# A change to a kernel

A Trainium2 kernel in raw Bass. Each change is traced through the code before it is run; then its result is given, and at the end why.

## The inputs

From the reference program:

~~~python
D_MODEL = 1024
BATCH = 1
SEQ = 256
DEPTH = 2
MLA_HEADS = 8
MLA_NOPE = 64
MLA_ROPE = 32
MLA_V = 64
MLA_QK = MLA_NOPE + MLA_ROPE
MLA_Q_RANK = 256
MLA_KV_RANK = 128
ROPE_THETA = 10000.0
Q_BLOCK = 128
MOBA_HEADS = 8
MOBA_HEAD_DIM = 64
MOBA_W = MOBA_HEADS * MOBA_HEAD_DIM
MOBA_BLOCK = 256
MOBA_TOPK = 3
MOBA_Q_CHUNK = 16
S5_GROUP = 16
S5_GROUPS = D_MODEL // S5_GROUP
S5_STATE = 64
S5_CHUNK = 128
DT_MIN = 1e-3
DT_MAX = 1e-1
D_FF = 4 * D_MODEL
EPS = 1e-6
N_EVEN = (DEPTH + 1) // 2
N_ODD = DEPTH // 2
IN_SIZES = [MLA_Q_RANK, MLA_KV_RANK, MLA_ROPE, MOBA_W, MOBA_W, MOBA_W]
IN_COLS = sum(IN_SIZES)
IN_SPLITS = [int(v) for v in np.cumsum(IN_SIZES)[:-1]]
MIX_WIDTH = MLA_HEADS * MLA_V + MOBA_W
DEPTH_2 = 1
D_MIX = D_MODEL
CONV_CH = D_MIX // 2
CONV_GROUPS = 8
CONV_K = 3
N_HEADS = 8
N_KV_HEADS = 2
HEAD_DIM = 64
ATTN_WIDTH = N_HEADS * HEAD_DIM
KV_WIDTH = N_KV_HEADS * HEAD_DIM
IN_WIDTH = 3 * CONV_CH + ATTN_WIDTH + 2 * KV_WIDTH
WINDOW = 128
BLOCK = 128
def setup_inputs(seed=0):
    out = dict(first_inputs(seed))
    for name, value in second_inputs(seed + 1).items():
        if name != "x":
            out[name + "_2"] = value
    return out
def setup_inputs(seed=0):
    import zlib
    import numpy as np
    out = dict(_drawn_inputs(seed))
    spreads = {}
    factors = {'mix_norm_g': 5.642,
     'g_cq': 8.0,
     'g_ckv': 8.0,
     'g_qn_mla': 8.0,
     'g_kn_mla': 8.0,
     'g_qn_moba': 8.0,
     'g_kn_moba': 8.0,
     'lam_re': 64.0,
     'lam_im': 30.368,
     'log_dt': 34.544,
     'b_re': 40.392,
     'b_im': 41.152,
     'c_re': 42.0,
     'c_im': 40.736,
     'b_ada_2': 3.953,
     'norm1_g_2': 2.674,
     'q_norm_g_2': 8.0,
     'k_norm_g_2': 8.0,
     'sinks_2': 200.0,
     'rel_bias_2': 11.591,
     'conv_out_g_2': 102.439,
     'attn_out_g_2': 100.492,
     'norm2_g_2': 30.16,
     'ffn_norm_g': 4.872,
     'peer_wq_2': 3.788,
     'peer_keys_2': 3.868,
     'peer_u_2': 4.853,
     'peer_v_2': 3.876}
    for name, (base, spread) in spreads.items():
        noise = np.random.default_rng([zlib.crc32(name.encode()), seed]).standard_normal(out[name].shape)
        drawn = base * np.exp(spread * noise) if base else spread * noise
        out[name] = jnp.asarray(drawn.astype(out[name].dtype))
    for name, factor in factors.items():
        out[name] = (out[name] * factor).astype(out[name].dtype)
    return out
~~~

## The kernel

This version passes the check below. Parts that the changes do not touch are left out, as marked.

~~~python
import math
from contextlib import ExitStack
import concourse.bass as bass
from concourse import mybir
import numpy as np
ALU = mybir.AluOpType
ACT = mybir.ActivationFunctionType
AX = mybir.AxisListType
F32 = mybir.dt.float32
F32R = mybir.dt.float32r
U32 = mybir.dt.uint32
I32 = mybir.dt.int32
# ... lines 13 to 21 left out
ND = 168
# ... lines 23 to 66 left out
        event = event if isinstance(event, tuple) else (event,)
# ... lines 68 to 99 left out
def build_in(ctx, nc, T, out):
# ... lines 101 to 105 left out
    ps = [ctx.enter_context(nc.psum_tensor(f"ps{i}", [128, 512], F32)) for i in range(8)]
    signals = []
    def sem(name):
        return ctx.enter_context(nc.semaphore(name))
# ... lines 110 to 125 left out
    bank = [signal(f"bank{i}_empty", Bank) for i in range(8)]
    hi_cut = signal("weights_hi")
    ahi_cut = signal("act_hi_cut")
    squared = signal("squared")
    rooted = signal("rooted")
    copied = signal("copied")
# ... lines 132 to 161 left out
    def V(off, *dims, p0=0, p1=128):
        n = 1
        for d in dims:
            n *= d
        ap = ar[p0:p1, off:off + n]
        if len(dims) == 2:
            ap = ap.rearrange("p (a b) -> p a b", a=dims[0])
        elif len(dims) == 3:
            ap = ap.rearrange("p (a b c) -> p a b c", a=dims[0], b=dims[1])
        return ap
# ... lines 172 to 176 left out
    def pb(i, *dims):
        n = 1
        for d in dims:
            n *= d
        ap = ps[i][:, 0:n]
        if len(dims) == 2:
            ap = ap.rearrange("p (a b) -> p a b", a=dims[0])
        elif len(dims) == 3:
            ap = ap.rearrange("p (a b c) -> p a b c", a=dims[0], b=dims[1])
        return ap
# ... lines 187 to 217 left out
    DEEP = (128 * ND, OFF_HN, OFF_HN + 1024, OFF_GB + 1024)
# ... lines 219 to 264 left out
    PROJ, QM, KV, KF, OO = 0, 3904, 5440, 7488, 9024
# ... lines 266 to 270 left out
    qm = V(QM, 2, 768)
    kv = V(KV, 2, 1024)
    q4 = qm.rearrange("p t (h d) -> p t h d", h=8)
    kf4 = V(KF, 2, 8, 96)
# ... lines 275 to 279 left out
    SQ_MOBA, SQ_K, SQ_Q = (SC + 3072, SC + 3584), SC + 3072, SC + 4608
# ... lines 281 to 372 left out
    last_gate = gate_cols[:, 8:16]
# ... lines 374 to 409 left out
    X = V(0, 128, ND)
    hT5 = V(20480, 8, 256)
    QP, SCO = 28672, 24576
    hU = V(SCO, 8, ND)
    row_h = [V(SCO + 2048, 1024), V(SCO + 3072, 1024), V(22528, 1024), V(23552, 1024)]
    row_acc, row_out = row_h, V(0, 8, 256)
    ROW_FIRST = (0, 32, 64, 80, 80 + LAST_ROWS)
    ROW_SUMS = {(24, 0): (0, LAST_ROWS + 16), (48, 0): (1, LAST_ROWS + 48), (60, 0): (2, LAST_ROWS)}
    N_ROWS = ROW_FIRST[4]
    row_g, row_a = [stat(f"rows {n}", N_ROWS) for n in ("gates", "products")]
    row_at = V(OFF_SM + SML["lre"][0], 96)[:, 0:N_ROWS]
# ... lines 421 to 423 left out
    passes = [("u", p) for p in range(N_ROWS)] + [("v", p) for p in range(N_ROWS)]
# ... lines 425 to 463 left out
    def spread_steps():
        n_left, s, emptied, known, late, due, queue = 4 * (64 - N_EARLY // 2), 0, 0, N_EARLY // 2, None, [], []
        n_spread = ND // 4
# ... lines 467 to 501 left out
        yield "late", late, ND
    def sync_program(e):
        e.dma_start(V(OFF_SM, SM_FIRST), T["small"][:, 0:SM_FIRST]).then_inc(small_in, 16)
        e.wait_ge(x_in[0], 16)
        for i, (_, source, _, _) in enumerate(plan):
# ... lines 507 to 511 left out
            if i == first_v - NRAW:
                e.wait_ge(*copied["u input"])
                e.dma_start(raw(first_v), plan[first_v][1]).then_inc(raw_place(first_v)[1], 16)
            if first_v < i < first_v + NRAW:
                e.wait_ge(*mm_done["spread", ND // 4 - NRAW + i - first_v])
# ... lines 517 to 526 left out
    def tensor_program(e):
# ... lines 528 to 604 left out
        def lin_tok(name, n, banks, ready, *use, ks=range(8), order=range(8)):
            for k in ks:
# ... lines 607 to 611 left out
                for t in range(2):
                    at_t = slice(t * 128, (t + 1) * 128)
# ... lines 614 to 616 left out
        def lin_tok_by_tiles(name, n, banks, ready, *use, order, between):
            yield from lin_tok(name, n, banks, ready, *use, ks=order[:4], order=order)
            yield from between
            pieces = []
            for t in range(2):
                at_t = slice(t * 128, (t + 1) * 128)
# ... lines 623 to 674 left out
        def heads_T(src, nh, d, rows, *key):
            for b in range((nh + 3) // 4):
                bk = head_bank(*key, b)
                if b == 0:
                    e.wait_ge(*scaled["heads", rows])
                bank[bk].take(e, "heads", key, b)
                for k in range(min(4, nh - 4 * b)):
                    o = (4 * b + k) * d
                    ins = e.transpose(ps[bk][0:d, k * 128:(k + 1) * 128], src[:, o:o + d], ident)
                ins.then_inc(*turned("heads", key, b))
                yield
        def mla_prep():
# ... lines 687 to 693 left out
            for t in range(2):
                yield from heads_T(V(KF + 768 * t, 768), 8, 96, "mla k", "mla", "k", t)
            for t in range(2):
                yield from heads_T(V(QM + 768 * t, 768), 8, 96, "mla q", "mla", "q", t)
        def moba_prep():
            for which in (1, 0):
                for t in range(2):
                    yield from heads_T(moba_rows(which, t), 8, 64, ("moba", which, t), "moba", which, t)
        def attention(name, att, ready):
            def scores(u):
# ... lines 704 to 709 left out
                if c["bias"] is None:
                    if u == 0:
                        e.wait_ge(*copied["mask"])
# ... lines 713 to 724 left out
            def values(u):
# ... lines 726 to 729 left out
                for h in range(2):
                    for kb in range(nk):
                        ins = mm(ps[bk][64 * h:64 * h + 64, 0:128], c["v"][h][kb], att.p(u)[:, h * nk + kb, :],
                                 kb == 0, kb == nk - 1)
                ins.then_inc(*mm_done(name, "values", u))
            yield from att_steps(att, (0, scores), (4, turn), (6, values))
        def ready0(u):
            if u == 0:
                e.wait_ge(*bank[head_bank("mla", "q", 1, 1)]["heads", ("mla", "q", 1), 1])
            if u == 8:
                e.wait_ge(*bank[7]["heads", ("moba", 0, 1), 1])
# ... lines 741 to 754 left out
        def down_last(name, j, side):
# ... lines 756 to 762 left out
            for t in range(2):
                at_t = slice(t * 128, (t + 1) * 128)
# ... lines 765 to 778 left out
        def down(name, units, layer, ada=None, side=iter(())):
            for j in range(units // 2):
# ... lines 781 to 784 left out
                for m in range(2):
                    for hf in range(2):
# ... lines 787 to 789 left out
                        for t in range(2):
                            if j == 0 and m == 0:
                                bank[2 + 2 * t + hf].take(e, name)
                            at_t = slice(t * 128, (t + 1) * 128)
# ... lines 794 to 851 left out
        def s5(values):
# ... lines 853 to 878 left out
            def out(b):
# ... lines 880 to 885 left out
                halves = [slice(64 * g, 64 * g + 64) for g in range(2)]
# ... lines 887 to 939 left out
        def conv(ready):
            for j in range(6):
                for m in range(2):
                    yield from lin_T("w_conv", 6 + j % 2, m, ready, "conv", j)
                yield
        def window():
# ... lines 946 to 954 left out
            def ready(u):
                if u < 2:
                    e.wait_ge(*bank[head_bank("window", "q", u, 0, 0)]["heads", ("window", "q", u, 0), 0])
                    e.wait_ge(*bank[head_bank("window", "k", u, 0)]["heads", ("window", "k", u), 0])
                elif 4 <= u < 6:
                    t = u - 4
                    e.wait_ge(*bank[head_bank("window", "q", t, 1, 0)]["heads", ("window", "q", t, 1), 0])
                if u == 0:
                    e.wait_ge(*win_p["bias"])
            yield from attention("window", window_att, ready)
        def group_rms(c, at_row):
# ... lines 966 to 972 left out
            e.wait_ge(*squared["group", c])
# ... lines 974 to 1018 left out
        def u_unit(j, m):
# ... lines 1020 to 1025 left out
            elif u == U_COPY:
                e.wait_ge(*copied["u input"])
# ... lines 1028 to 1031 left out
            for k in range(8):
                ins = mm(pb(j % 2, 2, ND)[:, m, :], w[:, k, :], src[:, k, 0:ND], k == 0, k == 7)
# ... lines 1034 to 1037 left out
        def rows_of_h():
# ... lines 1039 to 1047 left out
            e.wait_ge(*copied["part input"])
# ... lines 1049 to 1060 left out
                ins.then_inc(*mm_done("rows", n))
        def row_sum(g, at, k):
            n, o = ROW_FIRST[g + 1] - ROW_FIRST[g], 2 * ND + at
            if k == 0:
                e.wait_ge(*rows_v["pass", nth["v", ROW_FIRST[g + 1] - 1]])
            mm(ps[k][:, o:o + n], row_acc[g][:, 128 * k:128 * k + 128],
               (sm("i32"), sm("i32"), part_sum, last_sum)[g], False, False)
        def row_sums(g, at):
            for k in range(8):
                row_sum(g, at, k)
        def down_T(name):
            for j in range(63):
                hi, both_parts = HQ[j % 4][0], HQB[:, j % 4]
                for m in range(2):
                    first = j == 0 and m == 0
                    if (j, m) in ROW_SUMS:
                        row_sums(*ROW_SUMS[j, m])
                    for hf in range(2):
                        h, l = chunk(name)
                        if m == 0 and hf == 0:
                            e.wait_ge(*alo_cut[name, j])
                        for b in ((0, 2, 3, 1) if first else range(4)):
                            k, cols = 4 * hf + b, slice(128 * b, 128 * b + 128)
                            if first:
                                bank[k].take(e, name)
                            mm(pb(k, 2, ND), h[:, cols], both_parts[:, m, :, 0:ND], first, False)
                            ins = mm(pb(k, 2, ND)[:, 0, :], l[:, cols], hi[:, m, 0:ND], False, False)
                        ins.then_inc(*w_used())
            down_T_last(name)
        def down_T_last(name):
            hi, both_parts = HQ[63 % 4][0], HQB[:, 63 % 4]
            e.wait_ge(*alo_cut[name, 63])
            pieces = []
            def piece(i):
                while len(pieces) <= i:
                    pieces.append(chunk(name))
                return pieces[i]
            for hf in range(2):
                for b in range(4):
                    k, cols = 4 * hf + b, slice(128 * b, 128 * b + 128)
                    for m in range(2):
                        h, l = piece(2 * m + hf)
                        mm(pb(k, 2, ND)[:, 0, :], l[:, cols], hi[:, m, 0:ND], False, False)
                        ins = mm(pb(k, 2, ND), h[:, cols], both_parts[:, m, :, 0:ND], False, m == 1)
                        if m == 0:
                            row_sum(3, 0, k)
                    ins.then_inc(*mm_done("down bank", k))
        def back_to_tokens():
            for hf in range(2):
# ... lines 1110 to 1115 stand in the diff
                        ins = e.transpose(ps[bk][:, 128 * kk:128 * kk + 128],
                                          row_out[:, 4 * hf + kk, 128 * t:128 * t + 128], ident)
                    ins.then_inc(*mm_done("out", t, hf))
        e.wait_ge(*filled["zeros"])
        zeros = proj[:, 0, 0:128]
        for _ in range(9):
            mm(pb(2, 4, 128)[:, 0, :], zeros, zeros, True, True)
        e.wait_ge(*got_small)
        turn_x(0, 0, lambda t: e.wait_ge(x_in[t], 16))
        turn_x(0, 1, lambda t: None)
        keep_busy(8, 2, ident)
        in_ready = x_ready(0)
        run(lin_tok("w_in0", 512, (0, 1), in_ready, "in", 0))
        e.wait_ge(*got_rest)
        side = rank_norms()
        weave(lin_tok("w_in1", 512, (2, 3), in_ready, "in", 1), side)
        run(side)
        rank_matmuls()
        side = mla_prep()
        weave(lin_tok("w_in2", 512, (6, 7), in_ready, "in", 2), side)
        weave(lin_tok("w_in3", 416, (0, 1), in_ready, "in", 3), side)
        run(side)
        steps = mixer0()
        def mixed0(k):
            e.wait_ge(*bank[4]["mixer0", 2 * k])
            e.wait_ge(*bank[5]["mixer0", 2 * k + 1])
        def turn_half():
            for _ in range(4):
                yield
            turn_x(1, 0, lambda t: e.wait_ge(*bank[t]["w_o", 0]))
            yield
        first = lin_tok("w_o", 512, (0, 1), mixed0, "w_o", 0)
        for n, _ in enumerate(steps):
            if n >= mla_moba.n + N_STAGES - 1 - 8 - N_DRAIN:
                next(first)
        run(first)
        weave(lin_tok("w_o", 512, (2, 3), mixed0, "w_o", 1), turn_half())
        ffn(0, s5_tables(), lambda: turn_x(1, 1, lambda t: e.wait_ge(*bank[2 + t]["w_o", 1])))
        values = lin_tok("w_glu", 512, (0, 1), glu_ready, "glu_values", 0, ks=range(6))
        s5(values)
        glu(values)
        ffn(1, between=lambda: turn_x(3, 1, lambda t: e.wait_ge(*glu_v["added", 1, t])))
        norm(4)
        h_ready = norm_ready(4)
        run(lin_tok("w_qkv", 512, (0, 1), h_ready, "qkv", 0))
        run(lin_tok("w_qkv", 256, (2, 3), h_ready, "qkv", 1))
        gens = {c: group_rms(c, 3072 + 256 * c if c < 4 else 9216 + 256 * c) for c in (0, 2, 4, 6)}
        side = abreast(window(), groups(gens))
        weave(conv(h_ready), side)
# ... lines 1165 to 1206 left out
    def vector_program(e):
# ... lines 1208 to 1234 left out
        def mean_square(s):
            ss = stat(f"norm{s}", 3)[:, 0:2]
            e.wait_ge(*squared["norm", s])
# ... lines 1238 to 1247 left out
        def half_mean(s, tiles):
            ss = stat(f"norm{s}", 5)[:, 2 + tiles.start:2 + tiles.stop]
            e.wait_ge(*squared["norm", s, "half"])
# ... lines 1251 to 1276 left out
        def rank_norms():
            s4 = stat("ranks", 4)
            yield
            e.wait_ge(*squared["ranks"])
# ... lines 1281 to 1296 left out
                   ALU.mult).then_inc(bank[4 + t].sem, 1)
        cosv = sm("cos").rearrange("p (t a d) -> p t a d", t=2, a=1)
        sinv = sm("sin").rearrange("p (t a d) -> p t a d", t=2, a=1)
        rtmp = [V(SC + 2048 + 256 * m, 2, 8, 16) for m in range(4)]
        def rope_parts(src, nh):
            return src[:, :, :, 0:16], src[:, :, :, 16:32], [r[:, :, 0:nh, :] for r in rtmp]
        def rope_products(src, nh, name):
            c, s = B(cosv, [128, 2, nh, 16]), B(sinv, [128, 2, nh, 16])
            x1, x2, m = rope_parts(src, nh)
            if name == "q":
                e.wait_ge(*roped["k"])
            tt(m[0], x1, c, ALU.mult)
            tt(m[1], x2, s, ALU.mult)
            tt(m[2], x1, s, ALU.mult)
            tt(m[3], x2, c, ALU.mult).then_inc(*roped(name, "products"))
        def rope_sums(src, nh, name):
            x1, x2, m = rope_parts(src, nh)
            e.wait_ge(*roped[name, "products"])
            tt(x1, m[0], m[1], ALU.subtract)
            tt(x2, m[2], m[3], ALU.add).then_inc(*roped(name))
        def heads_sum(n, d, sq_at, event):
            r = stat(f"heads {event}", n)
            e.wait_ge(*squared["heads", event])
            e.tensor_reduce(r, V(sq_at, n, d), AX.X, ALU.add).then_inc(*stats("heads_sum", event))
            e.wait_ge(*stats["heads_sum", event])
            ts(r, r, 1.0 / d, EPS, ALU.mult, ALU.add).then_inc(*stats("heads_var", event))
        def heads_scale(src, n, d, event):
            r = stat(f"heads {event}", n)
            e.wait_ge(*rooted["heads", event])
            e.reciprocal(r, r).then_inc(*stats("heads_rs", event))
            e.wait_ge(*stats["heads_rs", event])
            tt(src, src, B(r.unsqueeze(2), [128, n, d]), ALU.mult).then_inc(*scaled("heads", event))
        def scale_heads(src, n, d, sq_at, event):
            yield
            heads_sum(n, d, sq_at, event)
            yield
            heads_scale(src, n, d, event)
        def moba_heads(which, t):
            return moba_rows(which, t).rearrange("p (a b) -> p a b", a=8)
        def moba_q():
            e.wait_ge(*bank[1]["in", 0])
            rope_products(kr4, 1, "k")
            rope_sums(kr4, 1, "k")
            for t in range(2):
                heads_sum(8, 64, SQ_MOBA[t], ("moba", 0, t))
            for t in range(2):
                heads_scale(moba_heads(0, t), 8, 64, ("moba", 0, t))
        def prepare():
            e.wait_ge(*bank[5]["uq"])
            rope_products(q4[:, :, :, 64:96], 8, "q")
# ... lines 1347 to 1363 stand in the diff
            for t in range(2):
                yield
                heads_scale(moba_heads(1, t), 8, 64, ("moba", 1, t))
        def attention(name, att):
            def mask(u):
                c = att.units[u]
                K, bk = c["K"], att.bank(u)
                sv, sp, nm = att.s(u), pb(bk, 2, K), att.NM[:, u, :]
                e.wait_ge(*mm_done[name, "scores", u])
                if c["bias"] is None:
                    e.tensor_reduce(nm, sp, AX.X, ALU.max, negate=True).then_inc(*masked(name, u))
                else:
                    if u >= 5:
                        e.wait_ge(*turned[name, u - 5])
                    if u == 0:
                        e.wait_ge(*gains["sinks"])
                    for h in range(2):
                        ins = e.tensor_tensor_reduce(sv[:, h, :], sp[:, h, :], c["bias"][:, h, :], -1.0,
                                                     c["less_sink"][:, h:h + 1], ALU.add, ALU.min, nm[:, h:h + 1])
                    ins.then_inc(bank[bk].sem, 1)
                    e.wait_ge(*bank[bk][name, u])
                    tt(att.SE[:, u, :], c["sink"], nm, ALU.add).then_inc(*masked(name, u))
            def norm(u):
                sv, dn = att.s(u), att.DN[:, u, :]
                if att.units[u]["sink"] is None:
                    e.wait_ge(*bank[att.bank(u)][name, u])
                else:
                    e.wait_ge(*exped[name, u])
                    tt(dn, dn, att.SE[:, u, :], ALU.add).then_inc(*shared(name, "sum", u))
                    e.wait_ge(*shared[name, "sum", u])
                e.reciprocal(dn, dn).then_inc(*shared(name, "inverse", u))
                e.wait_ge(*shared[name, "inverse", u])
                ts(sv[:, 0, :], sv[:, 0, :], dn[:, 0:1], None, ALU.mult)
                ts(sv[:, 1, :], sv[:, 1, :], dn[:, 1:2], None, ALU.mult).then_inc(*shared(name, u))
            def probs(u):
                bk = 2 + u % 2
                if u % 2 == 0 and name == "mixer0":
                    e.wait_ge(*turned[name, u])
                    if u >= 3:
                        e.wait_ge(*mm_done[name, "values", u - 3])
                    e.tensor_copy(att.p(u), pb(bk, att.units[u]["K"] // 64, 128)).then_inc(bank[bk].sem, 1)
            def low_result(u):
                if name == "mixer0":
                    hi, lo = att.units[u]["o"]
                    e.wait_ge(*ahi_cut["mixed0", u])
                    tt(lo, ps[4 + u % 2][:, 0:128], hi.bitcast(F32), ALU.subtract).then_inc(bank[4 + u % 2].sem, 1)
            yield from att_steps(att, (1, mask), (3, norm), (5, probs), (8, low_result))
        def add_to_x(bk, t, j, event, gate=None):
            xs = xr[:, t, 512 * j:512 * (j + 1)]
# ... lines 1413 to 1463 left out
        def ada_end():
# ... lines 1465 to 1467 left out
            tt(last_gate, last_gate, sm("bgate"), ALU.add).then_inc(*ada_v("last gate"))
# ... lines 1469 to 1483 left out
        def ffn(layer, side=iter(())):
# ... lines 1485 to 1523 left out
            half_mean(after, slice(1, 2))
            norm_scale(after, 1)
        def s5_tables():
            t1, t2 = V(TA, 8, 4, 16), V(TB, 8, 4, 16)
            def product(w, r, src, pr, pi):
                q = slice(8 * r, 8 * r + 8)
# ... lines 1530 to 1557 left out
            for r in range(4):
                yield from product(0, r, c5, PCR, PCI)
                yield from product(1, r, b5, PBR, PBI)
# ... lines 1561 to 1575 left out
            def double(k):
                n = 2 ** k
                lo, up = slice(0, n), slice(n, 2 * n)
# ... lines 1579 to 1596 left out
            def double_by_halves(k):
                n = 2 ** k
                lo, up = slice(0, n), slice(n, 2 * n)
                e.wait_ge(*tab_v["turn", k - 1])
                for half in range(2):
                    rows = slice(16 * half, 16 * half + 16)
# ... lines 1603 to 1621 left out
            for k in range(1, 5):
                yield from double(k)
            yield from double_by_halves(5)
# ... lines 1625 to 1629 left out
            for jj in range(4):
                rows = slice(32 * jj, 32 * jj + 32)
# ... lines 1632 to 1637 left out
        def gelu_low(b):
            c = slice(2 * b, 2 * b + 2)
# ... lines 1640 to 1642 left out
        def s5():
# ... lines 1644 to 1668 left out
            def back(b):
                q = slice(8 * b, 8 * b + 8)
# ... lines 1671 to 1725 left out
        def conv():
            ready = None
            for j in range(6):
                for m in range(2):
                    yield from lin_T()
# ... lines 1731 to 1736 left out
        def window():
            def heads(first, n):
                return pj2[:, :, first:first + 64 * n].rearrange("p t (a b) -> p t a b", a=n)
            def scale(n, event):
                r = stat(f"heads {event}", 2 * n)
                e.wait_ge(*rooted["heads", event])
                e.reciprocal(r, r).then_inc(*stats("heads_rs", event))
                e.wait_ge(*stats["heads_rs", event])
                src = heads(0 if n == 8 else 512, n)
                tt(src, src, B(r.rearrange("p (t a) -> p t a", t=2).unsqueeze(3), [128, 2, n, 64]),
                   ALU.mult).then_inc(*scaled("heads", event))
# ... lines 1748 to 1754 left out
            scale(2, "window k")
            yield
            scale(8, "window q")
            for _ in range(5):
                yield
            yield from attention("window", window_att)
# ... lines 1761 to 1790 left out
        def pick(t):
            if t == 0:
                e.wait_ge(*pick_v["gates", 1])
            for m in range(0, 16, 2):
                if m % 4 == 0:
                    e.wait_ge(*bank[score_bank(t, m // 4)]["key_scores", t, m // 4])
                yield from top16([(scs[:, t, i, :], TVa[:, i, :], TIa[:, i, :], TMP[i % 2][:, 0:128])
# ... lines 1798 to 1815 left out
            for h in range(0, 8, 2):
                yield from top16([(CAND[:, i, :], TV[:, i, :], TI[:, i, :], TMP[i % 2][:, 0:N_PAIRS]) for i in (h, h + 1)],
# ... lines 1818 to 1836 left out
            for which, pf, row, op in ((0, PM, "starts", ALU.is_ge), (1, PJf, "iota16", ALU.is_equal)):
                if which == 1:
                    e.wait_ge(*pick_v["split_f", t])
                for q in range(2):
                    r, h4 = slice(64 * q, 64 * q + 64), slice(4 * q, 4 * q + 4)
# ... lines 1842 to 1897 left out
        def row_indices():
            for g in range(2):
                old, s = slice(64 + 32 * g, 96 + 32 * g), slice(32 * g, 32 * g + 32)
                for sg in range(4):
                    new, cols = slice(32 * sg, 32 * sg + 32), slice(32 * sg, 32 * sg + 32)
                    stt(row_a[new, s], RIA[1][old, cols], 128.0, RIA[0][old, cols], ALU.mult, ALU.add)
                    e.tensor_copy(row_g[new, s], RIA[2][old, cols])
            s, last = slice(64, 80), slice(80, N_ROWS)
# ... lines 1906 to 1930 left out
        def row_pass(n):
# ... lines 1932 to 1937 left out
            if kind == "v" and p in ROW_FIRST:
                own = slice(ROW_FIRST[g], ROW_FIRST[g + 1])
# ... lines 1940 to 2018 left out
        for t in range(2):
# ... lines 2020 to 2024 left out
            if t == 0:
                half_mean(5, slice(0, 2))
# ... lines 2027 to 2071 left out
        for k in range(8):
            e.wait_ge(*copied["row_out", k])
            stt(row_out[:, k, 0:ND], pb(k, 2, ND)[:, 0, :], last_gate[:, k:k + 1], row_out[:, k, 0:ND], ALU.mult,
# ... lines 2075 to 2081 left out
    def scalar_program(e):
        at = dict(n=0, cut=0, last=end["peer_wq"] - 1)
        def act(o, a, f, **k):
            return e.activation(o, a, f, **k)
        def copy(o, a):
            return e.activation(o, a, ACT.Copy)
# ... lines 2088 to 2100 left out
        def cut_x(s, ks):
            for k in ks:
                if k % 2 == 0:
                    e.wait_ge(*turned["x", s, k // 2])
                ins = act(HH[:, k, :].rearrange("p (t n) -> p t n", t=2), turned_x(s, k), ACT.Copy,
                          scale=x_gain(s)[:, k:k + 1])
                if k % 2 == 1:
                    ins.then_inc(*ahi_cut("x", s, k // 2))
        def square(s, t, place):
            return act(place, xr[:, t, :], ACT.Square, accum_out=stat(f"norm{s}", 3)[:, t:t + 1])
        def squares(s, ready, places):
# ... lines 2112 to 2114 left out
            ins.then_inc(*squared("norm", s))
        def root(s, t):
            st = stat(f"norm{s}", 5)
            e.wait_ge(*squared["norm", s, t])
            e.wait_ge(*stats["eps" if s < 5 and t == 0 else "norm half", s])
            act(st[:, t:t + 1], st[:, t:t + 1], ACT.Sqrt, bias=st[:, 2 + t:3 + t],
                scale=1.0 / 1024).then_inc(*rooted("norm", s, t))
        def rows_roots(s, scratch, name):
# ... lines 2123 to 2126 left out
            act(V(scratch, 1024), xr[:, 0, :], ACT.Square, accum_out=st[:, 0:1]).then_inc(*squared("norm", s, 0))
            root(s, 0)
            e.wait_ge(*bank[4][name])
            act(V(scratch + 1024, 512), xr[:, 1, 0:512], ACT.Square,
                accum_out=st[:, 3:4]).then_inc(*squared("norm", s, "half"))
            e.wait_ge(*bank[5][name])
            act(V(scratch, 512), xr[:, 1, 512:1024], ACT.Square, accum_out=st[:, 1:2]).then_inc(*squared("norm", s, 1))
            root(s, 1)
        def half_squares(s, half, t, at):
            return act(V(20480 + 512 * (2 * half + t), 512), xr[:, t, 512 * half:512 * half + 512], ACT.Square,
                       accum_out=stat(f"norm{s}", 5)[:, at + t:at + t + 1])
        def norm(s, gain, shift):
# ... lines 2139 to 2142 left out
            for k in range(8):
                if k % 2 == 0:
                    e.wait_ge(*shifted["norm", s, k])
                    copy(HH[:, k, :], hT[:, k, :]).then_inc(*ahi_cut("norm", s, k))
                    act(hT[:, k + 1, :].rearrange("p (t n) -> p t n", t=2), pb(4 + k // 2, 2, 2, 128)[:, 1],
                        ACT.Identity, bias=shift[:, k + 1:k + 2],
                        scale=gain[:, k + 1:k + 2]).then_inc(bank[4 + k // 2].sem, 1)
# ... lines 2150 to 2154 left out
        def lin_tok(done=None, begun=0, cut=0):
            for k in range(begun, 8):
                if k >= cut:
                    chunk()
                if k == 7 and done is not None:
                    done()
                yield
        def lin_T(cut=0):
            for k in range(2):
                if k >= cut:
                    chunk()
                yield
        def in_block(j, cut=0):
            n = in_w[j]
            def done():
                e.wait_ge(w_used.sem, end[f"w_in{j}"])
                if j == 3:
                    copy(ident_r, ident).then_inc(*copied("mask"))
                if j == 0:
                    e.wait_ge(*stats["norm_rs", 0])
                for t in range(2):
                    act(proj[:, t, 512 * j:512 * j + n], pb(in_bank[j] + t, n), ACT.Copy,
                        scale=stat("norm0", 3)[:, t:t + 1]).then_inc(bank[in_bank[j] + t].sem, 1)
            return lin_tok(done, cut=cut)
        def rank_norms():
            s4 = stat("ranks", 4)
            e.wait_ge(*bank[1]["in", 0])
            act(V(SC + 768, 256), proj[:, 0, 0:256], ACT.Square, accum_out=s4[:, 0:1])
            act(V(SC + 1024, 128), proj[:, 0, 256:384], ACT.Square, accum_out=s4[:, 2:3]).then_inc(*squared("ranks", 0))
            e.wait_ge(*squared["ranks", 0])
            act(V(SC + 768, 256), proj[:, 1, 0:256], ACT.Square, accum_out=s4[:, 1:2])
            act(V(SC + 1024, 128), proj[:, 1, 256:384], ACT.Square, accum_out=s4[:, 3:4]).then_inc(*squared("ranks"))
            yield
            e.wait_ge(*stats["ranks_var"])
            act(s4, s4, ACT.Sqrt).then_inc(*rooted("ranks"))
            yield
            yield
            yield
        def rank_rows():
            for hf in range(2):
                e.wait_ge(*mm_done["ukv", hf])
                for t in range(2):
                    bk = 6 * t + hf
                    copy(kv[:, t, hf * 512:(hf + 1) * 512], pb(bk, 512)).then_inc(bank[bk].sem, 1)
            s5_angles()
            chunk()
            for t in range(2):
                heads_root(8, ("moba", 0, t))
            e.wait_ge(*mm_done["uq"])
            for t in range(2):
# ... lines 2205 to 2210 stand in the diff
            r = stat(f"heads {event}", n)
            e.wait_ge(*stats["heads_var", event])
            act(r, r, ACT.Sqrt).then_inc(*rooted("heads", event))
        def moba_heads(which, t):
            return moba_rows(which, t).rearrange("p (a b) -> p a b", a=8)
        def scale_heads(src, n, d, sq_at, event, before=None):
            r = stat(f"heads {event}", n)
            if before is not None:
                e.wait_ge(*stats["heads_sum", before])
            act(V(sq_at, n, d), src, ACT.Square).then_inc(*squared("heads", event))
            yield
            e.wait_ge(*stats["heads_var", event])
            act(r, r, ACT.Sqrt).then_inc(*rooted("heads", event))
            yield
        def heads_T(nh, d, t, dst, gain, scaled_gain, *key):
            for b in range((nh + 3) // 4):
                bk = head_bank(*key, b)
                m = min(4, nh - 4 * b)
                e.wait_ge(*turned["heads", key, b])
                if scaled_gain is not None:
                    e.wait_ge(*gains[scaled_gain])
                act(dst[0:d, 4 * b:4 * b + m, t * 128:(t + 1) * 128],
                    ps[bk][0:d, 0:m * 128].rearrange("p (a b) -> p a b", a=m), ACT.Copy,
                    scale=gain).then_inc(bank[bk].sem, 1)
                yield
        def prepare():
            e.wait_ge(*roped["k"])
            e.wait_ge(*bank[7]["ukv"])
            for t in range(2):
                copy(kf4[:, t, :, 64:96], B(kr4[:, t, :, :], [128, 8, 32]))
                ins = copy(kf4[:, t, :, 0:64], kv4[:, t, :, 0:64])
            ins.then_inc(*copied("mla k"))
# ... lines 2243 to 2261 stand in the diff
                heads_square(moba_heads(1, t), 8, 64, SQ_MOBA[t], ("moba", 1, t))
            yield from heads_T(8, 96, 0, qt1, sm("gqmla", 96), "gqmla", "mla", "q", 0)
            heads_root(8, ("moba", 1, 0))
            heads_root(8, ("moba", 1, 1))
            act(stat("exp table", 1), sm("ones")[:, 0:1], ACT.Exp)
            yield from heads_T(8, 96, 1, qt1, sm("gqmla", 96), "gqmla", "mla", "q", 1)
        def moba_prep():
            for which, dst, g in ((1, kt2, "gkmoba"), (0, qt2, "gqmoba")):
                for t in range(2):
                    yield from heads_T(8, 64, t, dst, sm(g, 64), "gqmoba" if which == 0 else None, "moba", which, t)
        def attention(name, att):
            def exps(u):
                c, sv, nm, bk = att.units[u], att.s(u), att.NM[:, u, :], att.bank(u)
                e.wait_ge(*masked[name, u])
                if c["bias"] is None and u >= 5:
                    e.wait_ge(*turned[name, u - 5])
                src = pb(bk, 2, c["K"]) if c["bias"] is None else sv
                for h in range(2):
                    ins = act(sv[:, h, :], src[:, h, :], ACT.Exp, bias=nm[:, h:h + 1],
                              scale=1.0 if c["bias"] is None else -1.0, accum_out=att.DN[:, u, h:h + 1])
                if c["sink"] is None:
                    ins.then_inc(bank[bk].sem, 1)
                else:
                    act(att.SE[:, u, :], att.SE[:, u, :], ACT.Exp).then_inc(*exped(name, u))
            def probs(u):
                bk = 2 + u % 2
                if u % 2 == 1 or name != "mixer0":
                    e.wait_ge(*turned[name, u])
                    if u >= 3:
                        e.wait_ge(*mm_done[name, "values", u - 3])
                    copy(att.p(u), pb(bk, att.units[u]["K"] // 64, 128)).then_inc(bank[bk].sem, 1)
            def result(u):
                bk = 4 + u % 2
                e.wait_ge(*mm_done[name, "values", u])
                if name == "mixer0":
                    copy(att.units[u]["o"][0], ps[bk][:, 0:128]).then_inc(*ahi_cut("mixed0", u))
                else:
                    copy(att.units[u]["o"], ps[bk][:, 0:128]).then_inc(bank[bk].sem, 1)
            yield from att_steps(att, (2, exps), (5, probs), (7, result))
        def mixer0():
            moba, steps = moba_prep(), attention("mixer0", mla_moba)
            for _ in range(8):
                next(steps)
                next(moba, None)
            run(moba)
            for n, _ in enumerate(steps, 8):
                if n >= mla_moba.n + N_STAGES - 1 - N_DRAIN:
                    chunk()
        def mix_out(side=iter(()), left=0, begun=0):
# ... lines 2311 to 2337 left out
        def ffn(layer, x_ready, side=iter(())):
# ... lines 2339 to 2351 left out
            for j in range(16):
# ... lines 2353 to 2364 left out
                elif j == 4:
                    x_ready(1)
                    square(s, 1, V(7168, 1024)).then_inc(*squared("norm", s))
                elif j == 12:
                    e.wait_ge(*squared["norm", s])
# ... lines 2370 to 2378 left out
        def s5_tables():
            yield
            e.wait_ge(*got_ssm)
            e.wait_ge(*squared["norm", 0])
            for ri in range(2):
                e.wait_ge(*tab_v["gain", ri])
                for g in range(2):
                    ins = act(masked_b[:, :, ri, 16 * g:16 * g + 16], b5[:, ri], ACT.Copy, scale=mask(g))
# ... lines 2387 to 2389 left out
            def spread(w, r, ri, g):
# ... lines 2391 to 2393 left out
                return act(dst, powers[w][ri], ACT.Copy, scale=mask(g, -1 if w == 0 and ri else 1))
# ... lines 2395 to 2510 left out
        def conv():
            for j in range(6):
                bk = 6 + j % 2
                for m in range(2):
                    yield from lin_T()
# ... lines 2516 to 2518 left out
        def window():
            e.wait_ge(*bank[1]["qkv", 0])
            act(V(12288, 2, 512), pj2[:, :, 0:512], ACT.Square).then_inc(*squared("heads", "window q"))
            e.wait_ge(*bank[3]["qkv", 1])
            act(V(13312, 2, 128), pj2[:, :, 512:640], ACT.Square).then_inc(*squared("heads", "window k"))
            for _ in range(4):
                yield
            heads_root(16, "window q")
            heads_root(4, "window k")
# ... lines 2528 to 2536 left out
            yield from attention("window", window_att)
        def group_rms(c, src, at_row, ready):
            r = stat(f"group{c}", 8)
            ready()
            act(V(at_row, 2, 256), src, ACT.Square).then_inc(*squared("group", c))
# ... lines 2542 to 2551 left out
        def pick():
            R3 = RIA[2].rearrange("p (h k) -> p h k", h=8)
            for t in (1, 0):
                for n in range(PICK_EXP[t]):
                    if t == 1 and n == PICK_ROWS - 2:
                        copy(part_h.rearrange("p k (a b) -> p k a b", a=8),
                             B(hT5[:, :, 176:192].unsqueeze(2), [128, 8, 8, 16]))
                        copy(last_rows.rearrange("p (a b) -> p a b", a=LAST_PARTS),
                             B(ident[:, ND - 128:48].unsqueeze(1), [128, LAST_PARTS, LAST_ROWS]))
                        copy(last_h.rearrange("p k (a b) -> p k a b", a=LAST_PARTS),
                             B(hT5[:, :, ND:176].unsqueeze(2),
                               [128, 8, LAST_PARTS, LAST_ROWS])).then_inc(*copied("part input"))
# ... lines 2564 to 2577 left out
        def one_hot(s):
# ... lines 2579 to 2581 left out
            for k in range(2, 4):
# ... lines 2583 to 2589 left out
                ins = act(ob[:, k, :], ob[:, k, :], ACT.Relu, bias=gT[:, n:n + 1], scale=ng[:, s, k - 2:k - 1])
# ... lines 2591 to 2600 left out
        def u_early(j):
            e.wait_ge(*u_done["unit", 2 * j + 1])
            act(X[:, 2 * j:2 * j + 2, :], pb(j % 2, 2, ND), ACT.Gelu_apprx_tanh).then_inc(bank[j % 2].sem, 1)
        scratch = dict(used=None)
        def u_late(j, to):
            bk = j % 2
            e.wait_ge(*u_done["unit", 2 * j + 1])
            if to < ND:
                ins = act(X[:, 2 * j:2 * j + 2, to:ND], pb(bk, 2, ND)[:, :, to:ND], ACT.Gelu_apprx_tanh)
            if to > 0:
# ... lines 2611 to 2613 left out
                ins = act(V(OFF_SCR, 2, 256)[:, :, 0:to], pb(bk, 2, ND)[:, :, 0:to], ACT.Gelu_apprx_tanh)
            ins.then_inc(bank[bk].sem, 1)
        def rows_of_h(ns):
            e.wait_ge(*pick_v[("axis", 1, 14), 4, 1])
            for n in ns:
                e.wait_ge(*mm_done["rows", n])
                half = slice(512 * (n % 2), 512 * (n % 2) + 512)
# ... lines 2621 to 2645 left out
        for t in range(2):
            heads_square(moba_heads(0, t), 8, 64, SQ_MOBA[t], ("moba", 0, t))
# ... lines 2648 to 2691 left out
        ins.then_inc(*squared("norm", 5, "half"))
        for t in range(2):
            e.wait_ge(*x_added[("w_out", 1), t])
            half_squares(5, 1, t, 0).then_inc(*squared("norm", 5, t))
            root(5, t)
        norm(5, stat("gain2", 8), modT[:, 2, :])
        for j in range(8):
            for m in range(2):
                if j + m > 0:
                    run(lin_T())
            e.wait_ge(w_used.sem, end["peer_wq"] - 32 + 4 * (j + 1))
            copy(qp[:, 2 * j:2 * j + 2, :], pb(j % 2, 2, 256)).then_inc(bank[j % 2].sem, 1)
            if j in (2, 4, 6):
                scores(j // 2 - 1)
        scores(3)
        side = pick()
        for j in range(N_EARLY // 2):
            for _ in range(4):
                next(side, None)
            u_early(j)
        run(side)
        e.wait_ge(*turned["picked", 0])
        for h in range(2):
            ins = copy(hU[:, 4 * h:4 * h + 4, :], hT5[:, 4 * h:4 * h + 4, 0:ND])
        ins.then_inc(*copied("u input"))
        waiting = []
        after_products = {nth["u", ROW_FIRST[g + 1] - 1] + 2: g for g in range(4)}
        def ready(j):
            if j == 0:
                e.wait_ge(*gated["spread", ND // 4 - 1])
            elif j == 1:
                e.wait_ge(*gated["u", 63])
        for what, *a in spread_steps():
            if what == "units":
                copy_rest(waiting)
            elif what == "row" and a[0] in after_products:
                row_gelu(after_products[a[0]])
            elif what == "cut":
                at["last"] = end["peer_wq"] + 1
                cut_ahead()
            elif what == "first":
                copy_rest(waiting)
                cut_pair("peer_v", 0, X[:, 0:2, :], ready)
            elif what == "ones":
                one_hot(*a)
            elif what == "empty":
                waiting.append(a)
            elif what == "late":
                copy_rest(waiting)
                u_late(*a)
        at["last"] = len(chunks) - 1
        down("peer_v", 128, lambda j: X[:, 2 * j:2 * j + 2, :], ready)
# ... lines 2744 to 2752 stand in the diff
                e.dma_start(out[0, 128 * t:128 * t + 128, 512 * hf:512 * hf + 512],
                            xr[:, t, 512 * hf:512 * hf + 512]).then_inc(out_done, 16)
        e.wait_ge(out_done, 64)
    def gpsimd_program(e):
        def tt(o, a, b, op):
            return e.tensor_tensor(o, a, b, op)
        e.wait_ge(*got_small)
        def lows(s):
            hT = V(20480, 8, 256)
            for k in POOL_LOWS:
                e.wait_ge(*ahi_cut["norm", s, k])
                tt(HL[:, k, :], hT[:, k, :], HH[:, k, :].bitcast(F32), ALU.subtract).then_inc(*alo_pool("norm", s, k))
        def ts(o, a, s1, s2, op0, op1=None):
            return e.tensor_scalar(o, a, s1, s2, op0, op1) if op1 is not None else e.tensor_scalar(o, a, s1, None, op0)
        step = dict(n=0)
        def then(ins):
            ins.then_inc(*tab_p("step", step["n"]))
            e.wait_ge(*tab_p["step", step["n"]])
            step["n"] += 1
        def s5_powers():
            L, LI, LT = sm("lre"), sm("lim"), sm("ldt")
            dt, em, ex, th, sn, cs, hs, t1, t2, xx, nn, rr, pp, s2n, kk = [trow(29 + k) for k in range(15)]
            cm1, are, aim, den = xx, nn, rr, pp
            cr, ci = trow(PCR), trow(PCI)
            LOG2E = 1.0 / math.log(2.0)
            def expo(want_em):
                then(ts(xx, xx, -87.0, 88.0, ALU.max, ALU.min))
                then(ts(nn, xx, LOG2E, 12582912.0, ALU.mult, ALU.add))
                then(ts(nn, nn, 12582912.0, None, ALU.subtract))
                then(ts(rr, nn, -0.693359375, None, ALU.mult))
                then(tt(rr, rr, xx, ALU.add))
                then(ts(pp, nn, 2.12194440e-4, None, ALU.mult))
                then(tt(rr, rr, pp, ALU.add))
                then(ts(pp, rr, 1.0 / 5040, 1.0 / 720, ALU.mult, ALU.add))
                for c in (1.0 / 120, 1.0 / 24, 1.0 / 6, 0.5, 1.0):
                    then(tt(pp, pp, rr, ALU.mult))
                    then(ts(pp, pp, c, None, ALU.add))
                then(tt(pp, pp, rr, ALU.mult))
                then(ts(nn, nn, 127.0, 8388608.0, ALU.add, ALU.mult))
                then(e.tensor_copy(s2n.bitcast(I32), nn))
                then(tt(pp, pp, s2n, ALU.mult))
                then(tt(ex, pp, s2n, ALU.add))
                if want_em:
                    then(ts(em, s2n, 1.0, None, ALU.subtract))
                    then(tt(em, em, pp, ALU.add))
            def square(dr, di, sr, si):
                tt(t1, sr, sr, ALU.mult)
                tt(t2, si, si, ALU.mult)
                then(tt(di, sr, si, ALU.mult))
                tt(dr, t1, t2, ALU.subtract)
# ... lines 2803 to 3064 left out
def kernel(**inputs):
    import concourse.bacc as _bacc
    from concourse import mybir as _mybir
    from concourse.bass_utils import run_bass_kernel_spmd as _run
# ... lines 3069 to 3079 left out
~~~

## The check

Each version is built for the chip and then run in the instruction-level simulator with its race detector on. The run must end, and the outputs must be finite and agree with the reference within bounds. A version can fail by a data race, a semaphore race, a deadlock, NaN or inf, wrong values, a read of memory that it has not written, or a refusal by the build. The simulator fills memory that was never written with NaN and refuses most reads of bytes that still belong to an earlier tile. The race detector takes semaphore waits and drains, with what follows from them, as order. Queue order serves between TensorE's matmuls and transposes, except in the row-tile case below; on another engine it does not order a compute instruction's write after an earlier compute instruction's read, whatever the distance. It also counts as data races, when nothing orders them, two engines on one PSUM bank and 32-partition quadrant, reads included; two matmuls from different row tiles of one tiling mode into one bank and quadrant; and two Pool instructions in which different Q7 cores both read or both write the same 16 partitions, the cores being counted from each operand's start partition. A wait on an engine's compute instruction covers its earlier compute instructions. Most reads of SBUF or PSUM bytes last written under another tensor's name are refused, padding included.

## Change 1, to the kernel above

~~~diff
--- before.py
+++ after.py
@@ -1110,6 +1110,7 @@
                 for t in range(2):
                     bk = 4 * hf + t
                     for k in range(4 * hf, 4 * hf + 4):
+                        e.wait_ge(*copied["row_sums", k])
                         e.wait_ge(*bank[k]["peer_v"])
                     bank[bk].take(e, "out", t, hf)
                     for kk in range(4):
@@ -1347,17 +1348,18 @@
             yield
             rope_sums(q4[:, :, :, 64:96], 8, "q")
             yield
+            yield
             heads_sum(16, 96, SQ_K, "mla k")
             yield
             yield
             heads_scale(V(KF, 16, 96), 16, 96, "mla k")
             yield
+            yield
             heads_sum(16, 96, SQ_Q, "mla q")
             yield
             yield
+            yield
             heads_scale(V(QM, 16, 96), 16, 96, "mla q")
-            yield
-            yield
             for t in range(2):
                 yield
                 heads_sum(8, 64, SQ_MOBA[t], ("moba", 1, t))
@@ -2205,6 +2207,13 @@
                 for hf in range(2):
                     bk = 2 + 2 * t + hf
                     copy(qm[:, t, hf * 384:(hf + 1) * 384], pb(bk, 384)).then_inc(bank[bk].sem, 1)
+        def heads_square_by_tiles(src, n, d, sq_at, event):
+            for t in range(2):
+                heads = slice(n // 2 * t, n // 2 * (t + 1))
+                ins = act(V(sq_at, n, d)[:, heads], src[:, heads], ACT.Square)
+                if t == 1:
+                    ins.then_inc(*squared("heads", event))
+                yield
         def heads_square(src, n, d, sq_at, event):
             act(V(sq_at, n, d), src, ACT.Square).then_inc(*squared("heads", event))
         def heads_root(n, event):
@@ -2243,19 +2252,16 @@
             yield
             e.wait_ge(*copied["mla k"])
             e.wait_ge(*stats["heads_sum", ("moba", 0, 1)])
-            heads_square(V(KF, 16, 96), 16, 96, SQ_K, "mla k")
+            yield from heads_square_by_tiles(V(KF, 16, 96), 16, 96, SQ_K, "mla k")
+            yield
+            heads_root(16, "mla k")
             yield
             e.wait_ge(*roped["q"])
-            heads_square(V(QM, 16, 96), 16, 96, SQ_Q, "mla q")
-            yield
-            heads_root(16, "mla k")
-            yield
-            yield
-            yield
-            heads_root(16, "mla q")
-            yield
+            yield from heads_square_by_tiles(V(QM, 16, 96), 16, 96, SQ_Q, "mla q")
             for t in range(2):
                 yield from heads_T(8, 96, t, kt1, sm("gkmla", 96), None, "mla", "k", t)
+                if t == 0:
+                    heads_root(16, "mla q")
             e.wait_ge(*bank[7]["in", 2])
             e.wait_ge(*stats["heads_sum", "mla q"])
             for t in range(2):
@@ -2744,9 +2750,9 @@
         for k in range(8):
             e.wait_ge(*mm_done["down bank", k])
             act(row_out[:, k, 0:ND], pb(k, 2, ND)[:, 1, :], ACT.Copy,
-                scale=last_gate[:, k:k + 1])
+                scale=last_gate[:, k:k + 1]).then_inc(*copied("row_out", k))
             act(row_out[:, k, ND:256], ps[k][:, 2 * ND:2 * ND + N_ROWS], ACT.Copy,
-                scale=last_gate[:, k:k + 1]).then_inc(*copied("row_out", k))
+                scale=last_gate[:, k:k + 1]).then_inc(*copied("row_sums", k))
         for hf in range(2):
             for t in range(2):
                 e.wait_ge(*x_added["peer", t, hf])
~~~

### Trace

1. The diff, hunk by hunk.
 - `back_to_tokens` (Tensor): adds `e.wait_ge(*copied["row_sums", k])` before `bank[k]["peer_v"]`, for k in 4*hf..4*hf+3.
 - Vector `prepare`: three `yield` lines added (before `heads_sum` "mla k", after `heads_scale` "mla k", before `heads_scale` "mla q"); two removed after it.
 - Scalar: new generator `heads_square_by_tiles`, two ACTIVATEs of 8 of 16 heads, one increment of `squared`.
 - Scalar `prepare`: "mla k" is squared and rooted first, then "mla q" is squared; `heads_root(16, "mla q")` moves between the two "mla k" `heads_T` calls. It touches `KF`, `QM`, `SQ_K`, `SQ_Q`, `squared`, `rooted`.
 - Scalar tail: `copied("row_out", k)` moves from the second ACTIVATE on bank k to the first; the second now increments `copied("row_sums", k)`.

2. The squares by tiles. With n = 16, t = 0 gives heads 0:8 and t = 1 gives 8:16, so source and destination are both [128, 8, 96]. The two pieces cover all 16 x 96 = 1536 words. Only t = 1 increments, and Vector's `e.wait_ge(*squared["heads", event])` in `heads_sum` comes before its reduce of `V(sq_at, n, d)`. Does that wait cover the t = 0 piece? A wait on an engine's compute instruction covers its earlier compute instructions, and t = 0 is earlier on Scalar. Closed.

3. Scratch overlap. `SQ_K` is SC+3072 to SC+4608 and `SQ_Q` is SC+4608 to SC+6144, which is disjoint. `SQ_MOBA` is SC+3072 and SC+3584, inside `SQ_K`. The "mla k" squares still follow `stats["heads_sum", ("moba", 0, 1)]`, so the old moba squares have been reduced. The later moba squares still follow `stats["heads_sum", "mla q"]`; that Vector reduce comes after the "mla k" reduce, which its own stats wait completes. Closed by those two waits.

4. Can the new Scalar order deadlock with Vector and Tensor?
 - Scalar: square k, root k (waits `heads_var` k), wait `roped["q"]`, square q, `heads_T` k 0, root q (waits `heads_var` q), `heads_T` k 1.
 - Vector: `rope_sums` q, `heads_sum` k, `heads_scale` k (waits `rooted` k), `heads_sum` q (waits `squared` q), `heads_scale` q (waits `rooted` q).
 - Tensor: `heads_T` k 0 and k 1 after `scaled` "mla k", then the q heads.
 - Root k needs `heads_sum` k, which needs `squared` k, already issued. `roped["q"]` precedes `heads_sum` k on Vector. `heads_T` k 0 needs `scaled` k, which needs `rooted` k, issued earlier. Root q needs `heads_sum` q, which needs `squared` q, also issued earlier. Every edge points backwards, so these lines hold no cycle.

5. Do the yield counts shift other woven work? From the first square to the first `heads_T`, Scalar had 1 + 5 = 6 yields; it now has 2 + 1 + 1 + 2 = 6. Vector gains 3 and loses 2, a net of one more, and the extra ones match the longer squares. The work woven between them is partly left out, so an effect on the weight ring cannot be excluded from the printed lines. Nothing printed shows a cycle.

6. `rooted` and `squared` counts. Each event has one increment, issued by Scalar. The "mla q" root still precedes the ("moba", 1, t) roots, and "mla k" still precedes "mla q". No two engines increment one event in the changed lines. Closed.

7. The tail, Tensor side. `row_out[:, k, ND:256]` is columns 168 to 255, written by the second ACTIVATE. The transposes of t = 1 read columns 128 to 255. Could they read before that write? `e.wait_ge(*copied["row_sums", k])` for all four k of the half comes before `bank[bk].take` and the transposes, and it also orders Scalar's read of bank bk before Tensor's overwrite. Closed for Tensor.

8. The tail, Vector side. Scalar, for each k:
 `act(row_out[:, k, 0:ND], pb(k, 2, ND)[:, 1, :], ...).then_inc(*copied("row_out", k))`
 `act(row_out[:, k, ND:256], ps[k][:, 2 * ND:2 * ND + N_ROWS], ...).then_inc(*copied("row_sums", k))`
 Vector, for each k:
 `e.wait_ge(*copied["row_out", k])`
 `stt(row_out[:, k, 0:ND], pb(k, 2, ND)[:, 0, :], last_gate[:, k:k + 1], ...)`
 In SBUF, Vector touches columns 0 to 167 of row k and the second ACTIVATE writes 168 to 255, so the bytes are disjoint. The first half of the data dependence, the [:, 1, :] product in `row_out`, is covered by the wait.

9. What of the bank? At k = 0 Vector reads `ps[0]` words 0 to 167, and the second ACTIVATE reads `ps[0]` from word 336. `row_out[:, k, ND:256]` has 88 columns, so N_ROWS is 88 and the read ends at 424. A bank holds 512 fp32 words, so both reads lie in bank 0, and both span all 128 partitions, hence all four quadrants. Is there an order between them? Vector's wait is met by the first ACTIVATE. The second is issued after that increment, so the wait does not cover it. Scalar has no wait between the two ACTIVATEs, and none on Vector's result before the second. The Tensor wait on `row_sums` orders only Tensor.

10. Same place for k = 3 and k = 7: only the bank number changes. Scalar can be in its second read of bank k exactly when Vector is released into the same bank. Before the change the increment sat on the second read, so both Scalar reads of bank k ended before Vector began. The Trainium skill's PSUM page states that ScalarE reading with VectorE reading on one bank and quadrant raises the collision, even at disjoint columns, and that colliding readers mostly get wrong data. The check counts such reads as a data race.

11. Could the left-out Vector lines after the `stt` save it? Anything after it comes too late to order the `stt` itself, and its wait on `copied["row_out", k]` is printed immediately before it. No printed wait on `row_sums` stands there.

12. Weighing. The `prepare` reordering keeps every dependency backwards, its squares are covered by the single increment, and its new operands are slices of legal ones; a small risk remains in the unseen woven work. The tail splits one completion signal in two and releases Vector into PSUM bank k while Scalar's `row_sums` read of that bank is unordered with it, for all eight banks on any schedule. The forecast is a data race report, a PSUM bank conflict between Scalar and Vector in the final `row_out` loop, first at bank 0.

Verdict before the run: it fails with a data race (chance of passing: 4 in 100).

### Result

The version failed with a data race.

~~~text
PsumBankConflict: PSUM bank conflict (core 0): DVE READ(ps0) and the earlier Activation READ(ps0) both use PSUM bank 0, partitions 0-31, and nothing orders them: the earlier instruction is Activation instruction #1528 and engine DVE is only synchronized with Activation instructions through #1527.
Prior Instruction I-4339 : ACT Activation out=[dt.float32@arena_set+168:[[44863, 128], [1, 88]]] in=[dt.float32@ps0_set+336:[[512, 128], [1, 88]], 0, dt.float32@arena_set+43887:[[44863, 128], [1, 1]], 0] func=ActivationFunctionType.Copy  update:S[copied]++1
Current Instruction I-9474 : DVE TensorScalarPtr wait:S[copied]>=5 out=[dt.float32@arena_set:[[44863, 128], [1, 168]]] in=[dt.float32@ps0_set:[[512, 128], [1, 168]], dt.float32@arena_set+43887:[[44863, 128], [1, 1]], dt.float32@arena_set:[[44863, 128], [1, 168]]] op0=AluOpType.mult reverse0=False op1=AluOpType.add reverse1=False apply_transpose=False is_tensor_scalar_addr=False is_scalar_tensor_tensor=True is_tensor_tensor_scan=False negate_second_output=False  update:S[bank0_empty]++1
~~~

## Trying a fix

Step 9 found this fault. Activation #1528 is the `row_sums` read at `ps0_set+336`; DVE's wait `copied>=5` reaches only #1527, the `row_out` increment. A repair must order the two reads of bank k, for all eight banks, keeping Vector's early release.

~~~diff
--- before.py
+++ after.py
@@ -2752,4 +2752,5 @@
             act(row_out[:, k, 0:ND], pb(k, 2, ND)[:, 1, :], ACT.Copy,
                 scale=last_gate[:, k:k + 1]).then_inc(*copied("row_out", k))
+            e.wait_ge(*bank[k]["peer_v"])
             act(row_out[:, k, ND:256], ps[k][:, 2 * ND:2 * ND + N_ROWS], ACT.Copy,
                 scale=last_gate[:, k:k + 1]).then_inc(*copied("row_sums", k))
~~~

Scalar now reads the row sums of bank k only after Vector's `stt`, whose message line shows the increment of `bank0_empty`. That `stt` needs only `row_out`, already issued, so no cycle arises. Tensor still waits for `row_sums` and `peer_v` before it overwrites a bank. The remaining risks are the unseen event numbering and the unseen work woven into `prepare`; both look small. Chance of passing: 88 in 100.

The patched version passed the check.

The run confirms that a Scalar wait on `bank[k]["peer_v"]` between the two ACTIVATEs clears the report, though the patched version was not run on a chip. It cures the fault and keeps Vector's release after the first ACTIVATE. It gives up overlap: Scalar's second read of bank k, and behind it in the queue the first ACTIVATE on bank k+1, now follow Vector's `stt` on bank k.

## Why change 1 failed

The check states the deciding rule: two engines on one PSUM bank and 32-partition quadrant need an order, reads included. Before the change the `row_out` increment sat on the second ACTIVATE, so Vector's wait covered both Scalar reads of the bank.

The Trainium skill's PSUM page reports that simultaneous ScalarE and VectorE reads of one bank and quadrant mostly return wrong data. On a chip the output can therefore be wrong when the two reads overlap in time.

The trace in hindsight. The forecast before the change was run was right. Steps 8 to 10 decided it, and they hold. Recounted: 256 - 168 = 88, 2 x 168 = 336, 336 + 88 = 424, under 512. Step 5's yields recount to 6 before and after on Scalar, and three added against two removed on Vector. Step 5 left an open doubt about the woven work on left-out lines; the patched version keeps the whole `prepare` reordering and passed, so that doubt is settled for the simulator.

To carry over. When one PSUM read is split in two, or its completion signal moves to the earlier of two reads, check that another engine's access to the same bank and 32-partition quadrant is still ordered with each of the reads, even when the columns and the SBUF bytes are disjoint.
